# A change to a kernel

A Trainium2 kernel in Tile. Each change is traced through the code before it is run; then its result is given, and at the end why.

## The inputs

From the reference program:

~~~python
D_MODEL = 2048
BATCH = 1
SEQ = 512
DEPTH = 1
CHUNK = 64
D_MIX = D_MODEL
D_CONV = D_MIX // 2
CONV_GROUPS = 8
CONV_WIDTH = 3
D_GLA_V = D_MIX - D_CONV
GLA_HEADS = 4
GLA_DV = D_GLA_V // GLA_HEADS
GLA_DK = GLA_DV // 2
D_GLA_K = GLA_HEADS * GLA_DK
GATE_RANK = 16
GATE_NORMALIZER = 16.0
D_FF = 4 * D_MODEL
EPS = 1e-6
IN_SIZES = (D_CONV, D_CONV, D_CONV, D_GLA_K, D_GLA_K, D_GLA_V, D_GLA_V, GATE_RANK)
D_IN = sum(IN_SIZES)
kernel_name = "hymba_conv_gla_sqrelu_block"
_drawn_inputs = setup_inputs
def setup_inputs(seed: int = 0) -> dict:
    key = jax.random.key(seed)
    ks = jax.random.split(key, 14)
    f32 = jnp.float32
    nrm = lambda k, shape, s: jax.random.normal(k, shape, f32) * s
    gain = lambda k, shape: 1.0 + 0.02 * jax.random.normal(k, shape, f32)
    return {
        "x": jax.random.normal(ks[0], (BATCH, SEQ, D_MODEL), f32),
        "norm1_g": gain(ks[1], (DEPTH, D_MODEL)),
        "w_in": nrm(ks[2], (DEPTH, D_MODEL, D_IN), D_MODEL ** -0.5),
        "w_gate_up": nrm(ks[3], (DEPTH, GATE_RANK, D_GLA_K), GATE_RANK ** -0.5),
        "b_gate": nrm(ks[4], (DEPTH, D_GLA_K), 0.1),
        "conv_w": nrm(ks[5], (DEPTH, D_CONV, CONV_WIDTH), CONV_WIDTH ** -0.5),
        "conv_norm_g": gain(ks[6], (DEPTH, D_CONV)),
        "gla_norm_g": gain(ks[7], (DEPTH, GLA_DV)),
        "w_out": nrm(ks[8], (DEPTH, D_MIX, D_MODEL), D_MIX ** -0.5),
        "norm2_g": gain(ks[9], (DEPTH, D_MODEL)),
        "w_ff1": nrm(ks[10], (DEPTH, D_MODEL, D_FF), D_MODEL ** -0.5),
        "w_ff2": nrm(ks[11], (DEPTH, D_FF, D_MODEL), D_FF ** -0.5),
        "norm_f_g": gain(ks[12], (D_MODEL,)),
    }
def setup_inputs(seed=0):
    import zlib
    import numpy as np
    out = dict(_drawn_inputs(seed))
    spreads = {}
    factors = {'b_gate': 3.608,
     'conv_norm_g': 4.672,
     'gla_norm_g': 7.89,
     'norm2_g': 3.511,
     'norm_f_g': 2.913}
    for name, (base, spread) in spreads.items():
        noise = np.random.default_rng([zlib.crc32(name.encode()), seed]).standard_normal(out[name].shape)
        drawn = base * np.exp(spread * noise) if base else spread * noise
        out[name] = __import__('jax').numpy.asarray(drawn.astype(out[name].dtype))
    for name, factor in factors.items():
        out[name] = (out[name] * factor).astype(out[name].dtype)
    return out
~~~

## The kernel

This version passes the check below. Parts that the changes do not touch are left out, as marked.

~~~python
from contextlib import ExitStack
import concourse.bass as bass
import concourse.tile as tile
from concourse import mybir
from concourse.masks import make_identity
from concourse._compat import with_exitstack
F32 = mybir.dt.float32
F32R = mybir.dt.float32r
AF = mybir.ActivationFunctionType
ALU = mybir.AluOpType
PSUM = bass.MemoryType.PSUM
P = 128
SEQ = 512
D = 2048
NT = SEQ // P
KT = D // P
D_CONV = 1024
NG = 8
HEADS = 4
DK = 128
DV = 256
CHUNK = 64
NCHUNK = SEQ // CHUNK
RANK = 16
D_FF = 4 * D
EPS = 1e-6
UNIT = 1056
HALF = SEQ // 2
NPAIR = D_FF // (2 * P)
FORMS = (1, 5, 7, 3, 6, 2, 4)
RAWS = 4
ORDERS = ((1, 3, 2, 5, 7, 6, 4), (1, 6, 5, 3, 7, 2, 4))
NCB = 6
Q0, K0, V0, O0, A0 = 3072, 3584, 4096, 5120, 6144
@with_exitstack
def hymba_kernel(
    ctx, tc, x, x_t, w_low, w_v, w_pairs, w_feat, w_gate, conv_w, conv_g, g1, g2, gla_g, gf,
    w_out, w_out_tail, w_ff1, w_ff2, w_ff2_short, w_ff2_last, out,
):
    nc = tc.nc
    V, S, T, G = nc.vector, nc.scalar, nc.tensor, nc.gpsimd
    const = ctx.enter_context(tc.tile_pool(name="const", bufs=1))
    act = ctx.enter_context(tc.tile_pool(name="act", bufs=1))
    wp = ctx.enter_context(tc.tile_pool(name="wp", bufs=2))
    front = ctx.enter_context(ExitStack())
    ps = front.enter_context(tc.tile_pool(name="ps", bufs=1, space=PSUM))
    def bank(name, tag="mm"):
        return ps.tile([P, 512], F32, name=name, tag=tag, bufs={"mm": 4, "aux": 2, "one": 2}[tag])
    def const_tile(name, shape, dt=F32):
        return const.tile(shape, dt, name=name, tag=name)
    def unit(src, n, name, pieces=1, before=None):
        raw = wp.tile([P, UNIT], F32, name=f"raw_{name}", tag="raw", bufs=RAWS)
        hi = wp.tile([P, UNIT], F32R, name=f"hi_{name}", tag="hi", bufs=3)
        lo = wp.tile([P, UNIT], F32R, name=f"lo_{name}", tag="lo", bufs=3)
        m = n // pieces
        for p in range(pieces):
            c = slice(p * m, (p + 1) * m)
            if before:
                before(p)
            nc.sync.dma_start(raw[:, c], src[:, c])
            S.copy(hi[:, c], raw[:, c])
            V.tensor_tensor(out=lo[:, c], in0=raw[:, c], in1=hi[:, c].bitcast(F32), op=ALU.subtract)
        return hi, lo
    def mm3(dst, l, r, start, stop):
        T.matmul(dst, l[0], r[0], start=start, stop=False)
        T.matmul(dst, l[0], r[1], start=False, stop=False)
        T.matmul(dst, l[1], r[0], start=False, stop=stop)
    def slot(name, i, shape):
        return act.tile(shape, F32R, name=name, tag=f"s{i}")
    pair_tiles = {}
    def parts(name, kt):
        if kt % 2 == 0 or (name, kt // 2) not in pair_tiles:
            pair_tiles[name, kt // 2] = [
                slot(f"{name}{p}_{kt // 2}", kt // 2 + 8 * n, [P, 2, SEQ]) for n, p in enumerate("hl")
            ]
        return [t[:, kt % 2, :] for t in pair_tiles[name, kt // 2]]
    def split_scaled(src, g, name, kt):
        hi, lo = parts(name, kt)
        S.activation(hi, src, AF.Copy, scale=g)
        V.scalar_tensor_tensor(out=lo, in0=src, scalar=g, in1=hi.bitcast(F32), op0=ALU.mult, op1=ALU.subtract)
        return hi, lo
    def split(src, name, kt, into=None):
        hi, lo = into or parts(name, kt)
        S.copy(hi, src)
        V.tensor_tensor(out=lo, in0=src, in1=hi.bitcast(F32), op=ALU.subtract)
        return hi, lo
    def rsqrt_of(dst, a, pool, name):
        t = pool.tile(list(a.shape), F32, name=f"t_{name}", tag=f"rs_t{a.shape[1]}", bufs=1)
        if a.shape[1] == SEQ:
            S.activation(dst, a, AF.Abs_reciprocal_sqrt)
            for _ in range(2):
                S.activation(t, dst, AF.Square)
                V.scalar_tensor_tensor(out=t, in0=t, scalar=0.5, in1=a, op0=ALU.mult, op1=ALU.mult)
                V.scalar_tensor_tensor(out=dst, in0=t, scalar=1.5, in1=dst, op0=ALU.subtract, op1=ALU.mult)
            return
        S.activation(dst, a, AF.Sqrt)
        V.reciprocal(dst, dst)
        V.scalar_tensor_tensor(out=t, in0=dst, scalar=-0.5, in1=dst, op0=ALU.mult, op1=ALU.mult)
        V.tensor_tensor(out=t, in0=t, in1=a, op=ALU.mult)
        V.scalar_tensor_tensor(out=dst, in0=t, scalar=1.5, in1=dst, op0=ALU.add, op1=ALU.mult)
    def sum_parts(dst, w, hl):
        T.matmul(dst, w, hl[0], start=True, stop=False)
        T.matmul(dst, w, hl[1], start=False, stop=True)
    def mean_eps(a, ss, n):
        V.tensor_scalar(out=a, in0=ss, scalar1=1.0 / n, scalar2=EPS, op0=ALU.mult, op1=ALU.add)
    g1t = const_tile("g1t", [P, KT])
    nc.gpsimd.dma_start(g1t, g1)
    warm = const_tile("warm", [P, 1])
    V.memset(warm, 1.0)
    S.activation(warm, warm, AF.Copy, scale=warm)
    ident = const_tile("ident", [P, P])
    make_identity(nc, ident)
    g2t = const_tile("g2t", [P, KT])
    cgt = const_tile("cgt", [P, NG])
    cwt = const_tile("cwt", [P, 3 * NG])
    for t, s in ((g2t, g2), (cgt, conv_g), (cwt, conv_w)):
# ... lines 117 to 124 left out
    onesr = const_tile("onesr", [P, P], F32R)
# ... lines 126 to 130 left out
        base=0, channel_multiplier=1,
# ... lines 132 to 138 left out
    V.memset(block[CHUNK:, 1:2], 1.0 / 16.0)
    def feature_major(wsrc, src, name, hook=None):
        b = bank(f"fm_{name}")
        for kt in range(KT):
            if kt % 8 == 0:
                h, l = unit(wsrc[:, kt * P : (kt + 8) * P], 1024, f"{name}_{kt}")
            c = slice(kt % 8 * P, (kt % 8 + 1) * P)
            mm3(b, (h[:, c], l[:, c]), src[kt], kt == 0, kt == KT - 1)
            if hook:
                hook(kt)
        return b
    def token_major(src, wsrc, w0, nunit, ncol, ktu, name, put, hook=None, before=None, ready=()):
        bs = [bank(f"tm_{name}{i}") for i in range(NT)]
        last = nunit * ktu - 1
# ... lines 153 to 168 left out
    def load_quarters(src, i0, n, name):
        raws = []
        for q in range(4):
            raw = wp.tile([P, UNIT], F32, name=f"raw_{name}{q}", tag="raw", bufs=RAWS)
            nc.sync.dma_start(raw[:, :n], src[i0 + q])
            raws.append(raw[:, :n])
        return raws
    def split_w(src, n, name):
        hi = wp.tile([P, UNIT], F32R, name=f"hi_{name}", tag="hi", bufs=3)
        lo = wp.tile([P, UNIT], F32R, name=f"lo_{name}", tag="lo", bufs=3)
        S.copy(hi[:, :n], src)
        V.tensor_tensor(out=lo[:, :n], in0=src, in1=hi[:, :n].bitcast(F32), op=ALU.subtract)
        return hi, lo
    def plus(in0, in1, n, name, into=None):
        w = into
        if w is None:
            w = sums[-1].tile([P, 1024], F32, name=f"w_{name}", tag="w", bufs=2)[:, :n]
        V.tensor_tensor(out=w, in0=in0, in1=in1, op=ALU.add)
        return w
# ... lines 188 to 190 left out
        def parts_of(f):
            if f in (5, 6) and 1 not in w:
                w[1] = plus(b11, b12, n, f"{name}5")
                w["early"] = f == 6
            if f == 6:
                w[3] = plus(w[1], b21, n, f"{name}6", None if w["early"] else w[1])
            if f == 4:
                w[4] = plus(w[3], b22, n, f"{name}4", w[3])
            if f == 7:
                w[7] = plus(b11, b21, n, f"{name}7")
            v = {1: b12, 3: b21, 2: b22, 5: w.get(1), 6: w.get(3), 4: w.get(4), 7: w.get(7)}[f]
            return split_w(v, n, f"{name}{f}")
        return parts_of
    keep = front.enter_context(ExitStack())
    kp = keep.enter_context(tc.tile_pool(name="kp", bufs=1))
    kk = kp.tile([P, NT, 512], F32, name="kk", tag="kk")
    alow = kp.tile([P, NT, RANK], F32, name="alow", tag="alow")
    ss1 = kp.tile([P, NT, 2], F32, name="ss1", tag="ss1")
    a1 = kp.tile([P, NT], F32, name="a1", tag="a1")
    r1sq = kp.tile([P, NT], F32, name="r1sq", tag="r1sq")
    def along_free(dst, col, factor, name, pool):
        b = bank(f"{name}_ps", "one")
        d = None
        for i in range(NT + 1):
            if i:
                T.matmul(b[:, (i - 1) * P : i * P], onesg, d, start=True, stop=True)
            if i < NT:
                d = pool.tile([P, P], F32, name=f"{name}_d{i}", tag="diag", bufs=1)
                V.tensor_scalar_mul(d, ident, col[:, i : i + 1])
                yield
        S.activation(dst, b, AF.Copy, scale=factor)
    v_keep = [tc.dram_tile([P, NT, DV], F32, name=f"v_keep{h}") for h in range(HEADS)]
    og_keep = [tc.dram_tile([P, 2, SEQ], F32, name=f"og_keep{h}") for h in range(HEADS)]
    q_keep = [tc.dram_tile([P, 2, SEQ], F32, name=f"q_keep{h}") for h in range(HEADS // 2)]
    cb_keep = [tc.dram_tile([P, 2, SEQ], F32, name=f"cb_keep{h}") for h in range(NCB // 2)]
    u = []
    w_ready = []
    yt = [None] * KT
    banks_taken = [0]
    def next_bank(name):
        tag = ("mm", "mm", "mm", "mm", "aux", "aux", "one", "one")[banks_taken[0] % 8]
        banks_taken[0] += 1
        return bank(name, tag)
    with tc.tile_pool(name="mb", bufs=1) as mb:
        sums.append(mb)
        uforms = [{} for _ in range(KT // 2)]
        xp = [None] * (KT // 2)
        def x_pair(p):
            tag = ("b4", "b4", "w")[p % 3]
            xp[p] = mb.tile([P, 2, SEQ], F32, name=f"xt_{p}", tag=tag, bufs={"b4": 4, "w": 2}[tag])
            return xp[p]
        def load_u(p):
            part = x_pair(p)
            nc.sync.dma_start(part, x_t[:, 2 * p : 2 * p + 2, :])
            for m in range(2):
                S.activation(part[:, m, :], part[:, m, :], AF.Copy, scale=g1t[:, 2 * p + m : 2 * p + m + 1])
                u.append(parts("u", 2 * p + m))
            hi, lo = pair_tiles["u", p]
            S.copy(hi, part)
            V.tensor_tensor(out=lo, in0=part, in1=hi.bitcast(F32), op=ALU.subtract)
        def load_first(kt):
            part = (xp[kt // 2] if kt % 2 else x_pair(kt // 2))[:, kt % 2, :]
            nc.sync.dma_start(part, x_t[:, kt, :])
            S.activation(part, part, AF.Copy, scale=g1t[:, kt : kt + 1])
            u.append(split(part, "u", kt))
        def u_forms(p):
            b = xp[p].rearrange("p a (b c) -> p (a b) c", b=2)
            t75, t63 = (
                mb.tile([P, 2, HALF], F32, name=f"uf{n}_{p}", tag=("q", "t", "x", "v")[p % 2 * 2 + n]) for n in range(2)
# ... lines 260 to 265 left out
            hi, lo = (mb.tile([P, 4, HALF], F32R, name=f"U{q}{p}", tag=f"U{q}{p}") for q in "hl")
# ... lines 267 to 303 left out
        def norm1():
            for i in range(NT):
                for c in range(2):
                    xi = mb.tile([P, D // 2], F32, name=f"x_{i}{c}", tag="b4", bufs=4)
                    nc.gpsimd.dma_start(xi, x[i * P : (i + 1) * P, c * (D // 2) : (c + 1) * (D // 2)])
                    S.activation(xi, xi, AF.Square, accum_out=ss1[:, i, c : c + 1])
                    yield
            V.tensor_reduce(out=a1, in_=ss1, op=ALU.add, axis=mybir.AxisListType.X)
            mean_eps(a1, a1, D)
            rsqrt_of(r1, a1, mb, "r1")
            V.tensor_tensor(out=r1sq, in0=r1, in1=r1, op=ALU.mult)
            yield from along_free(r1b, r1, float(P), "r1b", mb)
        steps1 = norm1()
        def project_v(n):
            dst = {f: next_bank(f"v_{n}{f}") for f in ORDERS[1]}
            had = {}
            def value(f, name, in1, kind):
                t = mb.tile([P, 2, HALF], F32, name=f"{name}_{n}", tag=name)
                V.tensor_tensor(out=t, in0=dst[f].rearrange("p (a b) -> p a b", a=2), in1=in1, op=kind)
                had[name] = t
            def block(f, q, in1, kind):
                t = mb.tile([P, 2, HALF], F32, name=f"c{q}_{n}", tag="b4", bufs=4)
                V.tensor_tensor(out=t, in0=dst[f].rearrange("p (a b) -> p a b", a=2), in1=in1, op=kind)
                nc.gpsimd.dma_start(v_keep[2 * n + q % 2][:, q // 2 * 2 : q // 2 * 2 + 2, :], t)
            for grp in range(2):
                forms = block_forms(w_v, 4 * (2 * n + grp), 1024, f"v{n}{grp}")
                for f in ORDERS[grp]:
# ... lines 331 to 345 left out
                    if f == 1:
                        had["q"] = mb.tile([P, 2, HALF], F32, name=f"q_{n}", tag="q")
# ... lines 348 to 363 left out
        for _ in steps1:
            pass
        def feature_pair(g, name):
            forms = block_forms(w_pairs, 4 * g, 1024, name)
            def product(f, dst, start):
                hi, lo = forms(f)
                for p in range(KT // 2):
                    c = slice(p * P, (p + 1) * P)
                    sh, sl = uforms[p][f]
                    for m, (l, r) in enumerate(((hi, sh), (hi, sl), (lo, sh))):
                        T.matmul(
                            dst[:, :HALF], l[:, c], r, start=start and p == m == 0,
                            stop=p == KT // 2 - 1 and m == 2, skip_group_check=True,
                        )
            def half(tag):
                return mb.tile([P, HALF], F32, name=f"{tag}_{name}", tag=tag)
            ba, bc, bd, bb, be = (next_bank(f"{k}_{name}") for k in "acdbe")
            y = mb.tile([P, 2, SEQ], F32, name=f"y_{name}", tag="b4", bufs=4)
            product(1, ba, True)
            q1 = half("q")
            S.copy(q1, ba[:, :HALF])
            product(5, bc, True)
            q5 = half("x")
            S.copy(q5, bc[:, :HALF])
            product(7, bd, True)
            product(3, bc, False)
            product(6, bb, True)
            u_ = half("t")
            V.tensor_tensor(out=u_, in0=bb[:, :HALF], in1=q1, op=ALU.subtract)
            v_ = half("v")
            V.tensor_tensor(out=v_, in0=bd[:, :HALF], in1=u_, op=ALU.add)
            V.tensor_tensor(out=y[:, 0, :HALF], in0=bc[:, :HALF], in1=u_, op=ALU.add)
            V.tensor_tensor(out=y[:, 0, HALF:], in0=q5, in1=v_, op=ALU.add)
            product(2, ba, False)
            product(4, be, True)
            S.copy(y[:, 1, :HALF], ba[:, :HALF])
            V.tensor_tensor(out=y[:, 1, HALF:], in0=be[:, :HALF], in1=v_, op=ALU.subtract)
            return y
        for g in range(HEADS):
            y = feature_pair(g, f"og{g}")
            V.tensor_tensor(
                out=y, in0=y, in1=r1b.rearrange("p (a b) -> p a b", a=1).to_broadcast([P, 2, SEQ]), op=ALU.mult
            )
            S.activation(y, y, AF.Silu)
            nc.gpsimd.dma_start(og_keep[g], y)
        for g in range(2):
            nc.gpsimd.dma_start(q_keep[g], feature_pair(HEADS + g, f"q{g}"))
        for g in range(NCB // 2):
            nc.gpsimd.dma_start(cb_keep[g], feature_pair(HEADS + 2 + g, f"cb{g}"))
    with tc.tile_pool(name="mix", bufs=1, reuse_waits="tile") as mix:
        def wide(name, tag, bufs=1):
            return mix.tile([P, NT, 512], F32, name=name, tag=tag, bufs=bufs)
        r1sb = mix.tile([P, SEQ], F32, name="r1sb", tag="r1sb")
        eab = mix.tile([P, SEQ], F32, name="eab", tag="eab")
        graw = mix.tile([96, 512], F32, name="graw", tag="cv")
        g3 = mix.tile([96, 512], F32R, name="g3", tag="ca")
        kd = [kk, wide("kk_odd", "kk2")]
        al3 = mix.tile([P, NT, 96], F32R, name="al3", tag="al3")
        alt = mix.tile([96, SEQ], F32R, name="alt", tag="up")
        dec_ps = bank("dec", "one")
        dec = mix.tile([P, HEADS * NCHUNK], F32, name="dec_s", tag="dec_s")
        def gate_alt():
            b = bank("altr", "aux")
            for i in range(NT):
                T.transpose(b[:96, i * P : (i + 1) * P], al3[:, i, :].bitcast(F32), ident)
            S.copy(alt, b[:96, :])
        mag = wide("mag", "og0")
        ls = wide("ls", "og1")
        def gate_in(i):
            b = bank(f"lg_{i}", "aux")
            T.matmul(b, alt[:, i * P : (i + 1) * P], g3, start=True, stop=True)
            S.activation(mag[:, i, :], b, AF.Abs)
            V.tensor_scalar_min(ls[:, i, :], b, 0.0)
        def gate_log():
            S.activation(mag, mag, AF.Exp, scale=-1.0)
            S.activation(mag, mag, AF.Ln, bias=1.0)
            V.tensor_tensor(out=ls, in0=ls, in1=mag, op=ALU.subtract)
        def gate_decay(i):
            hl = [mix.tile([P, 512], F32R, name=f"ls{p}_{i}", tag=f"{'hc'[i % 2]}{p}") for p in "hl"]
# ... lines 443 to 445 left out
            t = mix.tile([P, 512], F32, name=f"ge_{i}", tag="ha")
# ... lines 447 to 462 left out
        def load_head(h):
            vv = mix.tile([P, NT, DV], F32, name=f"vv_{h}", tag="vv", bufs=3)
            nc.gpsimd.dma_start(vv, v_keep[h])
            qt = mix.tile([P, SEQ], F32, name=f"q_{h}", tag="q", bufs=3)
            nc.gpsimd.dma_start(qt, q_keep[h // 2][:, h % 2, :])
            vq[h] = vv, qt
        og = []
        def gate_setup():
# ... lines 471 to 486 left out
            )
        def gates():
            yield from (None,) * 10
            gate_setup()
            yield from (None,) * 6
            gate_alt()
            yield from along_free(eab, a1, float(P) * EPS, "eab", mix)
            V.tensor_copy(g3, graw)
            V.tensor_tensor(out=g3[32:64], in0=graw[32:64], in1=g3[32:64].bitcast(F32), op=ALU.subtract)
            yield from (None,) * 3
            for i in range(NT):
                gate_in(i)
                yield
            gate_log()
            yield from (None,) * 20
            for i in range(NT):
                gate_decay(i)
                yield from (None,) * 4
            og.extend(wide(f"og_{n}", f"og{n}") for n in range(2))
            for h in range(HEADS):
                nc.gpsimd.dma_start(og[h // 2][:, h % 2 * 2 : h % 2 * 2 + 2, :], og_keep[h])
        def gla(h):
            state = [None]
            o = [bank(f"o_{h}{d}", "aux") for d in range(2)]
            if h + 2 < HEADS:
                load_head(h + 2)
            vv, qt = vq[h]
            for c in range(NCHUNK):
                i = c // 2
                kv = bank(f"kv_{c}{h}", "one")
                T.matmul(
                    kv[:, :DV], kd[c % 2][:, i, h * DK : (h + 1) * DK], vv[:, i, :],
                    start=True, stop=True,
                )
                st = mix.tile([P, DV], F32, name=f"st_{c}{h}", tag="st", bufs=4)
                if c == 0:
                    V.tensor_copy(st, kv[:, :DV])
                else:
                    V.scalar_tensor_tensor(
                        out=st, in0=state[0], scalar=dec[:, h * NCHUNK + c : h * NCHUNK + c + 1],
                        in1=kv[:, :DV], op0=ALU.mult, op1=ALU.add,
                    )
                state[0] = st
                yield from (None,) * 4
                t = slice(c * CHUNK, (c + 1) * CHUNK)
                for d in range(2):
                    T.matmul(
                        o[d][:, t], st[:, d * P : (d + 1) * P], qt[:, t], start=True, stop=True,
                        skip_group_check=True,
                    )
            sq = [mix.tile([P, SEQ], F32, name=f"osq_{h}{d}", tag=f"hs{d}") for d in range(2)]
            for d in range(2):
                S.activation(sq[d], o[d], AF.Square)
            V.tensor_tensor(out=sq[0], in0=sq[0], in1=sq[1], op=ALU.add)
            hl = [mix.tile([P, SEQ], F32R, name=f"os{p}_{h}", tag=f"h{p}") for p in "hl"]
            split(sq[0], None, None, hl)
            yield from (None,) * 8
            m = bank(f"om_{h}", "one")
            sum_parts(m, onesr, hl)
            a = mix.tile([P, SEQ], F32, name=f"oa_{h}", tag="ha")
            V.scalar_tensor_tensor(out=a, in0=m, scalar=0.5 / DK, in1=eab, op0=ALU.mult, op1=ALU.add)
            rs = mix.tile([P, SEQ], F32, name=f"ors_{h}", tag="hs1")
            rsqrt_of(rs, a, mix, f"o{h}")
            for d in range(2):
                k = 2 * h + d
                g = og[k // 4][:, k % 4, :]
                t = mix.tile([P, SEQ], F32, name=f"oy_{k}", tag="hs0")
                V.scalar_tensor_tensor(
                    out=t, in0=o[d], scalar=glag[:, d : d + 1], in1=rs, op0=ALU.mult, op1=ALU.mult
                )
                V.tensor_tensor(out=g, in0=t, in1=g, op=ALU.mult)
            yield
        yraw = []
        def conv(j, hook, hook_last):
            if j % 4 == 0:
                yraw.append(wide(f"y_{j}", "yr", bufs=2))
            if j < NCB:
                cb = mix.tile([P, SEQ], F32, name=f"cb_{j}", tag="cb", bufs=2)
                nc.gpsimd.dma_start(cb, cb_keep[j // 2][:, j % 2, :])
            n = 2 * j + max(0, j - NCB)
            b = feature_major(w_feat[n], u, f"cc{j}", hook)
            cc = mix.tile([P, SEQ], F32, name=f"cc_{j}", tag="cc")
            V.tensor_tensor(out=cc, in0=b, in1=r1sb, op=ALU.mult)
            b = feature_major(w_feat[n + 1], u, f"ch{j}", hook)
            up = mix.tile([P, SEQ + 2], F32, name=f"up_{j}", tag="up")
            V.memset(up[:, 0:2], 0.0)
            V.tensor_tensor(out=up[:, 2:], in0=b, in1=cc, op=ALU.mult)
            cv = mix.tile([P, SEQ], F32, name=f"cv_{j}", tag="cv")
            w = lambda k: cwt[:, 3 * j + k : 3 * j + k + 1]
            S.activation(cv, up[:, 0:SEQ], AF.Copy, scale=w(0))
            for k in (1, 2):
                V.scalar_tensor_tensor(
                    out=cv, in0=up[:, k : k + SEQ], scalar=w(k), in1=cv, op0=ALU.mult, op1=ALU.add
                )
            if j >= NCB:
                cb = feature_major(w_feat[n + 2], u, f"cb{j}", hook_last)
            V.tensor_tensor(out=cv, in0=cb, in1=cv, op=ALU.mult)
            sq = mix.tile([P, SEQ], F32, name=f"csq_{j}", tag="cc")
            S.activation(sq, cv, AF.Square)
            hl = [mix.tile([P, SEQ], F32R, name=f"cs{p}_{j}", tag=f"c{p}") for p in "hl"]
            split(sq, None, None, hl)
            def norm():
                m = bank(f"cm_{j}", "one")
                sum_parts(m, onesr, hl)
                a = mix.tile([P, SEQ], F32, name=f"ca_{j}", tag="ca")
                V.tensor_tensor(out=a, in0=m, in1=eab, op=ALU.add)
                rs = mix.tile([P, SEQ], F32, name=f"crs_{j}", tag="up")
                rsqrt_of(rs, a, mix, f"c{j}")
                V.scalar_tensor_tensor(
                    out=yraw[j // 4][:, j % 4, :], in0=cv, scalar=cgt[:, j : j + 1], in1=rs,
                    op0=ALU.mult, op1=ALU.mult,
                )
            return norm
        def y_conv(j):
            yt[8 + j] = split(yraw[j // 4][:, j % 4, :], "y", 8 + j)
        def y_last(kt):
            if kt < 8:
                yt[kt] = split(og[kt // 4][:, kt % 4, :], "y", kt)
            elif kt < 15:
                y_conv(kt - 8)
            if kt in (5, 9):
                w_ready.append(unit(w_out[len(w_ready)], 1024, f"ready{kt}"))
        def all_steps():
            yield from gates()
            for h in range(HEADS):
                yield from gla(h)
                yield from (None,) * 6
        steps = all_steps()
        norm = None
        for j in range(NG):
            calls = [0]
            def hook(kt):
                if calls[0] == 18 and norm:
                    norm()
                calls[0] += 1
                next(steps, None)
            norm = conv(j, hook, y_last if j == NG - 1 else hook)
            if j == NG - 2:
                for _ in steps:
                    pass
        norm()
        y_conv(NG - 1)
    keep.close()
    a_keep = [tc.dram_tile([7, P, 4, HALF], F32, name=f"a_keep{q}") for q in range(8)]
    a_parts = {q: [tc.dram_tile([4, P, 4, HALF], F32R, name=f"a_{e}{q}") for e in "hl"] for q in range(0, 8, 2)}
    a_last = tc.dram_tile([2, P, 4, HALF], F32, name="a_last")
    c_keep = [[tc.dram_tile([P, 2, HALF], F32, name=f"c_keep{n}{q}") for q in range(4)] for n in range(4)]
    sums.append(ctx.enter_context(tc.tile_pool(name="wt", bufs=1, reuse_waits="tile")))
    hf = ctx.enter_context(tc.tile_pool(name="hf", bufs=1))
    late = ExitStack()
    res = late.enter_context(tc.tile_pool(name="res", bufs=1))
    chunks = [slice(0, 512), slice(512, 1024), slice(1024, 1536), slice(1536, 1792), slice(1792, 2048)]
    xs = [
        [res.tile([P, c.stop - c.start], F32, name=f"xr_{n}{i}", tag=f"x{n}{i}") for i in range(NT)]
        for n, c in enumerate(chunks)
    ]
    for n, c in enumerate(chunks):
        for i in range(NT):
            nc.gpsimd.dma_start(xs[n][i], x[i * P : (i + 1) * P, c])
    ss2 = const_tile("ss2", [P, NT, 5])
    r2 = const_tile("r2", [P, NT])
    wide_forms = {}
    hforms = [{} for _ in range(KT // 2)]
    PLACES = {7: 0, 5: 1, 3: 2, 1: 3, 6: 5, 2: 6, 4: 7}
    def h_pair(p, pool):
        h = pool.tile([P, 8, HALF], F32, name=f"h_{p}", tag="h", bufs=1)
# ... lines 653 to 665 left out
        V.tensor_tensor(out=h[:, 5, :], in0=h[:, 3, :], in1=h[:, 1, :], op=ALU.subtract)
        V.tensor_tensor(out=h[:, 2, :], in0=h[:, 6, :], in1=h[:, 5, :], op=ALU.subtract)
        if p < 4:
            if p == 0:
                for n, f in enumerate(FORMS):
                    wide_forms[f] = [
                        hf.tile([P, 4, HALF], F32R, name=f"S{q}{f}", tag=f"h{2 * n + m}") for m, q in enumerate("hl")
# ... lines 673 to 678 left out
        for e, (a, b) in enumerate(((0, 4), (5, 8))):
            hi, lo = (
                act.tile([P, 4, HALF], F32R, name=f"S{q}{p}{e}", tag=f"s{2 * (p - 4) + e + 8 * m}")
# ... lines 682 to 690 left out
    with tc.tile_pool(name="n2", bufs=1) as n2:
        def out_chunk(n, wsrc, w0, nunit, ncol, ktu, hook, ready=()):
            def put(i, b):
                xc = xs[n][i]
                V.tensor_tensor(out=xc, in0=b[:, :ncol], in1=xc, op=ALU.add)
                sq = bank(f"sq2_{n}{i}", "one")
                S.activation(sq[:, :ncol], xc, AF.Square, accum_out=ss2[:, i, n : n + 1])
                for c in range(chunks[n].start, chunks[n].stop, HALF):
                    keep_x = c_keep[c % 1024 // HALF][i // 2 * 2 + c // 1024]
                    nc.gpsimd.dma_start(keep_x[:, i % 2, :], xc[:, c - chunks[n].start :][:, :HALF])
            token_major(yt, wsrc, w0, nunit, ncol, ktu, f"op{n}", put, hook, None, ready)
        def pairs_at(at):
            return lambda j: [h_pair(p, n2) for p in at.get(j, ())]
# ... lines 704 to 712 left out
        a2 = n2.tile([P, NT], F32, name="a2", tag="a2")
        V.tensor_reduce(out=a2, in_=ss2, op=ALU.add, axis=mybir.AxisListType.X)
# ... lines 715 to 717 left out
        V.tensor_tensor(out=r2, in0=r2, in1=a2, op=ALU.mult)
        V.tensor_tensor(out=r2, in0=r2, in1=r2, op=ALU.mult)
    late.close()
    front.close()
    fb = ctx.enter_context(tc.tile_pool(name="fb", bufs=1, space=PSUM, reuse_waits="tile"))
    def fbank(name):
        return fb.tile([P, 512], F32, name=name, tag="fb", bufs=8)
    stage = ctx.enter_context(tc.tile_pool(name="stage", bufs=1, reuse_waits="tile"))
    PLACE = {1: 0, 2: 1, 4: 2, 7: 3, 5: 4, 6: 5, 3: 6}
    first = [(hf, f"h{n}") for n in range(14)]
    second = [(act, f"s{k + 8 * m}") for e in range(2) for k in range(e, 8, 2) for m in range(2)]
    def in_slot(slot, name, dt=F32R):
        return slot[0].tile([P, 4, HALF], dt, name=name, tag=slot[1])
    aforms = {}
    raw_forms = {}
    def form_load(blk, grp, k):
        f = ORDERS[grp][k]
        if grp == 0 and PLACE[f] > 2:
            aforms[blk, 0, f] = [in_slot(first[2 * k + e], f"a{'hl'[e]}{blk}0{f}") for e in range(2)]
            for dst, src in zip(aforms[blk, 0, f], a_parts[2 * blk]):
                nc.gpsimd.dma_start(dst, src[PLACE[f] - 3])
            return
        m = 2 if (blk, grp) == (3, 1) else 4
        name = f"st_{blk}{grp}{f}"
        raw = stage.tile([P, 4, HALF], F32, name=name, tag="st", bufs=4)
        nc.gpsimd.dma_start(raw[:, :m, :], a_keep[2 * blk + grp][PLACE[f]][:, :m, :])
        raw_forms[blk, grp, k] = raw
    def form_split(blk, grp, k):
        f = ORDERS[grp][k]
        raw = raw_forms[blk, grp, k]
# ... lines 748 to 755 left out
        V.tensor_tensor(out=lo[:, :m, :], in0=raw[:, :m, :], in1=hi[:, :m, :].bitcast(F32), op=ALU.subtract)
        aforms[blk, grp, f] = hi, lo
    AGENDA_FIRST = (
# ... lines 759 to 761 left out
    AGENDA = (
# ... lines 763 to 771 left out
        for p, _, what, g, k in sorted(todo, key=lambda t: t[:2]):
            agenda.setdefault((8 * blk - 2 + p // 7, p % 7), []).append((what, blk, g, k))
    def on_agenda(*key):
        for what, *args in agenda.get(key, ()):
            what(*args)
    with tc.tile_pool(name="f1", bufs=1, reuse_waits="tile") as f1:
        for g in range(NPAIR):
            forms = block_forms(w_ff1, 4 * g, 1024, f"f1_{g}") if g else first_forms
            def product(f, dst, start, pairs=range(8)):
                if g or f not in ready:
                    ready[f] = forms(f)
# ... lines 783 to 794 left out
            def half(name, bufs=2):
                return f1.tile([P, HALF], F32, name=f"{name}_{g}", tag=name, bufs=bufs)
            ba, bc, bd, bb, be = (fbank(f"f1{k}_{g}") for k in "acdbe")
            y = f1.tile([P, 8, HALF], F32, name=f"y_{g}", tag="y", bufs=2)
# ... lines 799 to 843 left out
            hi = stage.tile([P, 4, HALF], F32R, name=f"yh_{g}", tag="st", bufs=4)
# ... lines 845 to 850 left out
    with tc.tile_pool(name="ff", bufs=1, reuse_waits="tile") as ff:
        def product2(blk, grp, f, m, dst, hi, lo):
            ah, al = aforms[blk, grp, f]
            for k in range(m):
                c = slice(k * HALF, (k + 1) * HALF)
                for i in range(2):
                    t = slice(i * P, (i + 1) * P)
                    d = dst[:, i * HALF : (i + 1) * HALF]
                    for e, (l, r) in enumerate(((ah, hi), (ah, lo), (al, hi))):
                        T.matmul(
                            d, l[:, k, t], r[:, c], start=grp == k == i == e == 0,
                            stop=grp == 1 and k == m - 1 and e == 2, skip_group_check=True,
                        )
        def evict(blk, n, f, dst, had):
            p = dst[f].rearrange("p (a b) -> p a b", a=2)
            def value(name, in0, in1, kind, bufs):
                t = ff.tile([P, 2, HALF], F32, name=f"{name}_{blk}{n}", tag=name[0], bufs=bufs)
                V.tensor_tensor(out=t, in0=in0, in1=in1, op=kind)
                return t
            def block(q, in0, in1, kind):
                t = value(f"c{q}", in0, in1, kind, 4)
                for i in range(2):
                    k = q // 2 * 2 + i
                    S.activation(t[:, i, :], t[:, i, :], AF.Copy, scale=r2[:, k : k + 1])
                nc.gpsimd.dma_start(c_keep[n][q], t, accum_op=ALU.add)
            if f == 1:
                had["q"] = ff.tile([P, 2, HALF], F32, name=f"q_{blk}{n}", tag="q", bufs=1)
# ... lines 878 to 892 left out
        def load_x(n):
            for i in range(NT):
                for c in range(2):
                    nc.gpsimd.dma_start(x3t[i][c][:, n, :], c_keep[n][i // 2 * 2 + c][:, i % 2, :])
# ... lines 897 to 919 left out
        slots = first + second[:7]
        taken = [0]
        def next_slot(name):
            taken[0] += 1
            return in_slot(slots[taken[0] - 1], name)
        def pair_split(src, name):
            hi, lo = next_slot(f"{name}h"), next_slot(f"{name}l")
            S.copy(hi, src)
            V.tensor_tensor(out=lo, in0=src, in1=hi.bitcast(F32), op=ALU.subtract)
            return hi, lo
        w2 = {}
        def last_weights(n):
            for j in range(2):
                raw = wp.tile([P, UNIT], F32, name=f"raw_e{n}{j}", tag="raw", bufs=RAWS)
                nc.sync.dma_start(raw[:, :1024], w_ff2_last[2 * n + j])
                hi, lo = pair_split(raw[:, :1024].rearrange("p (a b) -> p a b", a=4), f"w{n}{j}")
                for e in range(2):
                    w2[n, 2 * j + e] = [t[:, 2 * e : 2 * e + 2, :].rearrange("p a b -> p (a b)") for t in (hi, lo)]
# ... lines 938 to 941 left out
        for g in range(2):
            raw = stage.tile([P, 4, HALF], F32, name=f"st_e{g}", tag="st", bufs=4)
# ... lines 944 to 949 left out
        gft = [stage.tile([P, 4, HALF], F32, name=f"gft{c}", tag="st", bufs=4) for c in range(2)]
# ... lines 951 to 954 left out
        ss3 = ff.tile([P, NT, 4], F32, name="ss3", tag="ss3")
        def flat(t, n):
            return t[n // 2][:, 2 * (n % 2) : 2 * (n % 2) + 2, :].rearrange("p a b -> p (a b)")
        for i in range(NT):
# ... lines 959 to 961 left out
            for n in order:
# ... lines 963 to 969 left out
                sq = ff.tile([P, 2, HALF], F32, name=f"sq3_{n}{i}", tag="c", bufs=4)
# ... lines 971 to 973 left out
            a3 = ff.tile([P, 1], F32, name=f"a3_{i}", tag="a3", bufs=2)
            r3 = ff.tile([P, 1], F32, name=f"r3_{i}", tag="r3", bufs=2)
# ... lines 976 to 982 left out
            V.scalar_tensor_tensor(
                out=x3[3], in0=x3[3], scalar=r3, in1=flat(gft, 3), op0=ALU.mult, op1=ALU.mult
            )
            for n in (2, 0, 3, 1):
                nc.sync.dma_start(out[t, cs[n]], x3[n])
def laid_out(inputs):
    import numpy as np
    get = lambda n: np.ascontiguousarray(inputs[n])
    def units(w, ktu, ncol):
        k, n = w.shape
        w = w.reshape(k // (P * ktu), ktu, P, n // ncol, ncol).transpose(3, 0, 2, 1, 4)
        return np.ascontiguousarray(w).reshape(-1, P, ktu * ncol)
    w = get("w_in")[0]
    t0 = np.concatenate([w[:, A0:], w[:, K0:V0]], axis=1)
    feat = []
    for j in range(NG):
        for base in (D_CONV, 2 * D_CONV) + (0,) * (j >= NCB):
            feat.append(w[:, base + j * P : base + (j + 1) * P])
    wo = np.concatenate([get("w_out")[0][1024:], get("w_out")[0][:1024]])
    ff2 = get("w_ff2")[0]
    def quarters(w, m):
        w = w.reshape(m, 2, P, 2, 4, HALF).transpose(4, 1, 3, 2, 0, 5).reshape(4, 4, P, m * HALF)
        return w[:, [1, 0, 2, 3]]
    f2 = np.stack([quarters(ff2[1024 * q : 1024 * (q + 1)], 4) for q in range(7)])
    f2_full = np.concatenate([f2[:6].reshape(3, 2, 4, 4, P, 1024).transpose(0, 2, 1, 3, 4, 5).reshape(-1, P, 1024),
                              f2[6].reshape(-1, P, 1024)])
    def feature_pairs(w):
        n = w.shape[1] // (2 * P)
        w = w.reshape(8, 2, P, n, 2, P).transpose(3, 1, 4, 2, 0, 5).reshape(n, 4, P, 8 * P)
        return np.ascontiguousarray(w[:, [1, 0, 2, 3]]).reshape(4 * n, P, 8 * P)
    wv = w[:, V0:O0].reshape(2, 4, 2, P, 2, 2, HALF).transpose(4, 0, 2, 5, 3, 1, 6).reshape(4, 4, P, 4 * HALF)
    return {
        "x": get("x")[0],
        "x_t": get("x")[0].T.reshape(KT, P, SEQ).transpose(1, 0, 2),
        "w_low": units(t0, 4, 264),
        "w_v": np.ascontiguousarray(wv[:, [1, 0, 2, 3]]).reshape(-1, P, 4 * HALF),
        "w_pairs": feature_pairs(np.concatenate([w[:, O0:A0], w[:, Q0:K0], w[:, : NCB * P]], axis=1)),
        "w_feat": units(np.concatenate(feat, axis=1), 16, 128),
        "w_gate": np.concatenate([get("w_gate_up")[0], get("b_gate")], axis=0),
        "conv_w": get("conv_w")[0].reshape(NG, P, 3).transpose(1, 0, 2).reshape(P, 3 * NG),
        "conv_g": get("conv_norm_g")[0].reshape(NG, P).T,
        "g1": get("norm1_g")[0].reshape(KT, P).T,
        "g2": get("norm2_g")[0].reshape(KT, P).T,
        "gla_g": get("gla_norm_g")[0].reshape(2, P).T,
        "gf": get("norm_f_g")[None],
        "w_out": units(wo[:, :1536], 2, 512),
        "w_out_tail": units(wo[:, 1536:], 4, HALF),
        "w_ff1": feature_pairs(get("w_ff1")[0]),
        "w_ff2": f2_full,
        "w_ff2_short": quarters(ff2[7168:7680], 2).reshape(-1, P, 512),
        "w_ff2_last": units(ff2[7680:], 2, 512),
    }
def build(nc, shapes):
    args = [nc.dram_tensor(f"in_{n}", s, F32, kind="ExternalInput").ap() for n, s in shapes.items()]
    args.append(nc.dram_tensor("out_0", (SEQ, D), F32, kind="ExternalOutput").ap())
    with tile.TileContext(nc) as tc:
        hymba_kernel(tc, *args)
def kernel(**inputs):
    import numpy as np
    import concourse.bacc as bacc
    from concourse.bass_utils import run_bass_kernel_spmd
    arrays = {n: np.ascontiguousarray(a) for n, a in laid_out(inputs).items()}
    nc = bacc.Bacc("TRN2", target_bir_lowering=False, num_devices=1, dynamic_dma_scratch_size=8192)
    build(nc, {n: a.shape for n, a in arrays.items()})
    r = run_bass_kernel_spmd(nc, [{f"in_{n}": a for n, a in arrays.items()}], core_ids=[0])
    return r.results[0]["out_0"][None]
~~~

## The check

Each version is built for the chip and then run in the instruction-level simulator with its race detector on. The run must end, and the outputs must be finite and agree with the reference within bounds. A version can fail by a data race, a semaphore race, a deadlock, NaN or inf, wrong values, a read of memory that it has not written, or a refusal by the build. The simulator fills memory that was never written with NaN and refuses most reads of bytes that still belong to an earlier tile. Tile gives a tile its slot at its first write; tiles of one tag take their slots in the order in which the code first writes them, while other ready work may be reordered; a deadlock over slots is found when the kernel is built. The race detector takes semaphore waits and drains, with what follows from them, as order. Queue order serves between TensorE's matmuls and transposes, except in the row-tile case below; on another engine it does not order a compute instruction's write after an earlier compute instruction's read, whatever the distance. It also counts as data races, when nothing orders them, two engines on one PSUM bank and 32-partition quadrant, reads included; two matmuls from different row tiles of one tiling mode into one bank and quadrant; and two Pool instructions in which different Q7 cores both read or both write the same 16 partitions, the cores being counted from each operand's start partition. A wait on an engine's compute instruction covers its earlier compute instructions. Most reads of SBUF or PSUM bytes last written under another tensor's name are refused, padding included.

## Change 1, to the kernel above

~~~diff
--- before.py
+++ after.py
@@ -30,7 +30,7 @@
 FORMS = (1, 5, 7, 3, 6, 2, 4)
 RAWS = 4
 ORDERS = ((1, 3, 2, 5, 7, 6, 4), (1, 6, 5, 3, 7, 2, 4))
-NCB = 6
+NPRE = 2
 Q0, K0, V0, O0, A0 = 3072, 3584, 4096, 5120, 6144
 @with_exitstack
 def hymba_kernel(
@@ -88,10 +88,9 @@
         t = pool.tile(list(a.shape), F32, name=f"t_{name}", tag=f"rs_t{a.shape[1]}", bufs=1)
         if a.shape[1] == SEQ:
             S.activation(dst, a, AF.Abs_reciprocal_sqrt)
-            for _ in range(2):
-                S.activation(t, dst, AF.Square)
-                V.scalar_tensor_tensor(out=t, in0=t, scalar=0.5, in1=a, op0=ALU.mult, op1=ALU.mult)
-                V.scalar_tensor_tensor(out=dst, in0=t, scalar=1.5, in1=dst, op0=ALU.subtract, op1=ALU.mult)
+            S.activation(t, dst, AF.Square)
+            V.scalar_tensor_tensor(out=t, in0=t, scalar=-0.5, in1=a, op0=ALU.mult, op1=ALU.mult)
+            V.scalar_tensor_tensor(out=dst, in0=t, scalar=1.5, in1=dst, op0=ALU.add, op1=ALU.mult)
             return
         S.activation(dst, a, AF.Sqrt)
         V.reciprocal(dst, dst)
@@ -222,7 +221,8 @@
     v_keep = [tc.dram_tile([P, NT, DV], F32, name=f"v_keep{h}") for h in range(HEADS)]
     og_keep = [tc.dram_tile([P, 2, SEQ], F32, name=f"og_keep{h}") for h in range(HEADS)]
     q_keep = [tc.dram_tile([P, 2, SEQ], F32, name=f"q_keep{h}") for h in range(HEADS // 2)]
-    cb_keep = [tc.dram_tile([P, 2, SEQ], F32, name=f"cb_keep{h}") for h in range(NCB // 2)]
+    cb_keep = [tc.dram_tile([P, 2, SEQ], F32, name=f"cb_keep{h}") for h in range(NG // 2)]
+    ch_keep = [[tc.dram_tile([P, 2, SEQ], F32, name=f"{n}_keep{h}") for h in range(NPRE // 2)] for n in ("cc", "ch")]
     u = []
     w_ready = []
     yt = [None] * KT
@@ -399,27 +399,36 @@
             S.copy(y[:, 1, :HALF], ba[:, :HALF])
             V.tensor_tensor(out=y[:, 1, HALF:], in0=be[:, :HALF], in1=v_, op=ALU.subtract)
             return y
-        for g in range(HEADS):
-            y = feature_pair(g, f"og{g}")
+        def times_r1(y):
             V.tensor_tensor(
                 out=y, in0=y, in1=r1b.rearrange("p (a b) -> p a b", a=1).to_broadcast([P, 2, SEQ]), op=ALU.mult
             )
+        for g in range(HEADS):
+            y = feature_pair(g, f"og{g}")
+            times_r1(y)
             S.activation(y, y, AF.Silu)
             nc.gpsimd.dma_start(og_keep[g], y)
-        for g in range(2):
-            nc.gpsimd.dma_start(q_keep[g], feature_pair(HEADS + g, f"q{g}"))
-        for g in range(NCB // 2):
-            nc.gpsimd.dma_start(cb_keep[g], feature_pair(HEADS + 2 + g, f"cb{g}"))
+        g0 = HEADS
+        for n in range(2):
+            for g in range(NPRE // 2):
+                y = feature_pair(g0, f"c{'ch'[n]}{g}")
+                times_r1(y)
+                nc.gpsimd.dma_start(ch_keep[n][g], y)
+                g0 += 1
+        for keep_to in (*q_keep, *cb_keep):
+            nc.gpsimd.dma_start(keep_to, feature_pair(g0, f"p{g0}"))
+            g0 += 1
     with tc.tile_pool(name="mix", bufs=1, reuse_waits="tile") as mix:
         def wide(name, tag, bufs=1):
             return mix.tile([P, NT, 512], F32, name=name, tag=tag, bufs=bufs)
         r1sb = mix.tile([P, SEQ], F32, name="r1sb", tag="r1sb")
         eab = mix.tile([P, SEQ], F32, name="eab", tag="eab")
-        graw = mix.tile([96, 512], F32, name="graw", tag="cv")
-        g3 = mix.tile([96, 512], F32R, name="g3", tag="ca")
+        temps = wide("temps", "yr", 2)
+        graw = temps[:96, 0, :]
+        g3 = temps[:96, 1, :].bitcast(F32R)
         kd = [kk, wide("kk_odd", "kk2")]
         al3 = mix.tile([P, NT, 96], F32R, name="al3", tag="al3")
-        alt = mix.tile([96, SEQ], F32R, name="alt", tag="up")
+        alt = temps[:96, 2, :].bitcast(F32R)
         dec_ps = bank("dec", "one")
         dec = mix.tile([P, HEADS * NCHUNK], F32, name="dec_s", tag="dec_s")
         def gate_alt():
@@ -557,20 +566,27 @@
                 V.tensor_tensor(out=g, in0=t, in1=g, op=ALU.mult)
             yield
         yraw = []
-        def conv(j, hook, hook_last):
+        def conv(j, hook, hook_last, before_last):
             if j % 4 == 0:
                 yraw.append(wide(f"y_{j}", "yr", bufs=2))
-            if j < NCB:
-                cb = mix.tile([P, SEQ], F32, name=f"cb_{j}", tag="cb", bufs=2)
-                nc.gpsimd.dma_start(cb, cb_keep[j // 2][:, j % 2, :])
-            n = 2 * j + max(0, j - NCB)
-            b = feature_major(w_feat[n], u, f"cc{j}", hook)
+            cb = mix.tile([P, SEQ], F32, name=f"cb_{j}", tag="cb", bufs=2)
+            nc.gpsimd.dma_start(cb, cb_keep[j // 2][:, j % 2, :])
             cc = mix.tile([P, SEQ], F32, name=f"cc_{j}", tag="cc")
-            V.tensor_tensor(out=cc, in0=b, in1=r1sb, op=ALU.mult)
-            b = feature_major(w_feat[n + 1], u, f"ch{j}", hook)
             up = mix.tile([P, SEQ + 2], F32, name=f"up_{j}", tag="up")
             V.memset(up[:, 0:2], 0.0)
+            if j < NPRE:
+                nc.gpsimd.dma_start(cc, ch_keep[0][j // 2][:, j % 2, :])
+                nc.gpsimd.dma_start(up[:, 2:], ch_keep[1][j // 2][:, j % 2, :])
+                yield from (None,) * 8
+                b = up[:, 2:]
+            else:
+                n = 2 * (j - NPRE)
+                b = feature_major(w_feat[n], u, f"cc{j}", hook)
+                V.tensor_tensor(out=cc, in0=b, in1=r1sb, op=ALU.mult)
+                before_last()
+                b = feature_major(w_feat[n + 1], u, f"ch{j}", hook_last)
             V.tensor_tensor(out=up[:, 2:], in0=b, in1=cc, op=ALU.mult)
+            yield
             cv = mix.tile([P, SEQ], F32, name=f"cv_{j}", tag="cv")
             w = lambda k: cwt[:, 3 * j + k : 3 * j + k + 1]
             S.activation(cv, up[:, 0:SEQ], AF.Copy, scale=w(0))
@@ -578,25 +594,25 @@
                 V.scalar_tensor_tensor(
                     out=cv, in0=up[:, k : k + SEQ], scalar=w(k), in1=cv, op0=ALU.mult, op1=ALU.add
                 )
-            if j >= NCB:
-                cb = feature_major(w_feat[n + 2], u, f"cb{j}", hook_last)
+                yield
             V.tensor_tensor(out=cv, in0=cb, in1=cv, op=ALU.mult)
             sq = mix.tile([P, SEQ], F32, name=f"csq_{j}", tag="cc")
             S.activation(sq, cv, AF.Square)
             hl = [mix.tile([P, SEQ], F32R, name=f"cs{p}_{j}", tag=f"c{p}") for p in "hl"]
+            yield
             split(sq, None, None, hl)
-            def norm():
-                m = bank(f"cm_{j}", "one")
-                sum_parts(m, onesr, hl)
-                a = mix.tile([P, SEQ], F32, name=f"ca_{j}", tag="ca")
-                V.tensor_tensor(out=a, in0=m, in1=eab, op=ALU.add)
-                rs = mix.tile([P, SEQ], F32, name=f"crs_{j}", tag="up")
-                rsqrt_of(rs, a, mix, f"c{j}")
-                V.scalar_tensor_tensor(
-                    out=yraw[j // 4][:, j % 4, :], in0=cv, scalar=cgt[:, j : j + 1], in1=rs,
-                    op0=ALU.mult, op1=ALU.mult,
-                )
-            return norm
+            yield from (None,) * 8
+            m = bank(f"cm_{j}", "one")
+            sum_parts(m, onesr, hl)
+            a = mix.tile([P, SEQ], F32, name=f"ca_{j}", tag="ca")
+            V.tensor_tensor(out=a, in0=m, in1=eab, op=ALU.add)
+            rs = mix.tile([P, SEQ], F32, name=f"crs_{j}", tag="up")
+            rsqrt_of(rs, a, mix, f"c{j}")
+            V.scalar_tensor_tensor(
+                out=yraw[j // 4][:, j % 4, :], in0=cv, scalar=cgt[:, j : j + 1], in1=rs,
+                op0=ALU.mult, op1=ALU.mult,
+            )
+            yield
         def y_conv(j):
             yt[8 + j] = split(yraw[j // 4][:, j % 4, :], "y", 8 + j)
         def y_last(kt):
@@ -606,25 +622,38 @@
                 y_conv(kt - 8)
             if kt in (5, 9):
                 w_ready.append(unit(w_out[len(w_ready)], 1024, f"ready{kt}"))
+        def in_turn(*gens):
+            for g in gens:
+                yield from g
         def all_steps():
-            yield from gates()
+            ahead = in_turn(*(conv(j, None, None, None) for j in range(NPRE)))
+            for _ in gates():
+                next(ahead, None)
+                yield
+            yield from ahead
             for h in range(HEADS):
                 yield from gla(h)
                 yield from (None,) * 6
         steps = all_steps()
-        norm = None
-        for j in range(NG):
-            calls = [0]
-            def hook(kt):
-                if calls[0] == 18 and norm:
-                    norm()
-                calls[0] += 1
+        rest = [iter(())]
+        calls = [0]
+        def hook(kt):
+            calls[0] += 1
+            next(steps, None)
+            if calls[0] % 2:
                 next(steps, None)
-            norm = conv(j, hook, y_last if j == NG - 1 else hook)
-            if j == NG - 2:
-                for _ in steps:
+            next(rest[0], None)
+        def flush():
+            for g in (steps, rest[0]):
+                for _ in g:
                     pass
-        norm()
+        for j in range(NPRE, NG):
+            last = j == NG - 1
+            g = conv(j, hook, y_last if last else hook, flush if last else lambda: None)
+            next(g)
+            rest[0] = g
+        for _ in rest[0]:
+            pass
         y_conv(NG - 1)
     keep.close()
     a_keep = [tc.dram_tile([7, P, 4, HALF], F32, name=f"a_keep{q}") for q in range(8)]
@@ -995,9 +1024,10 @@
     w = get("w_in")[0]
     t0 = np.concatenate([w[:, A0:], w[:, K0:V0]], axis=1)
     feat = []
-    for j in range(NG):
-        for base in (D_CONV, 2 * D_CONV) + (0,) * (j >= NCB):
+    for j in range(NPRE, NG):
+        for base in (D_CONV, 2 * D_CONV):
             feat.append(w[:, base + j * P : base + (j + 1) * P])
+    pairs = [w[:, O0:A0], *(w[:, c : c + NPRE * P] for c in (D_CONV, 2 * D_CONV)), w[:, Q0:K0], w[:, : NG * P]]
     wo = np.concatenate([get("w_out")[0][1024:], get("w_out")[0][:1024]])
     ff2 = get("w_ff2")[0]
     def quarters(w, m):
@@ -1016,7 +1046,7 @@
         "x_t": get("x")[0].T.reshape(KT, P, SEQ).transpose(1, 0, 2),
         "w_low": units(t0, 4, 264),
         "w_v": np.ascontiguousarray(wv[:, [1, 0, 2, 3]]).reshape(-1, P, 4 * HALF),
-        "w_pairs": feature_pairs(np.concatenate([w[:, O0:A0], w[:, Q0:K0], w[:, : NCB * P]], axis=1)),
+        "w_pairs": feature_pairs(np.concatenate(pairs, axis=1)),
         "w_feat": units(np.concatenate(feat, axis=1), 16, 128),
         "w_gate": np.concatenate([get("w_gate_up")[0], get("b_gate")], axis=0),
         "conv_w": get("conv_w")[0].reshape(NG, P, 3).transpose(1, 0, 2).reshape(P, 3 * NG),
~~~

### Trace

1. The hunks, in order.
 - Constant `NCB = 6` becomes `NPRE = 2`.
 - `rsqrt_of`, 512-wide branch: one Newton step instead of two; tag `rs_t512`.
 - DRAM tiles: `cb_keep` grows from 3 to 4; `ch_keep` is new, 2 lists of 1 tile.
 - `mb` part: `times_r1` is factored out; the pair groups become og 0-3, cc 4, ch 5, q 6-7, cb 8-11.
 - `mix` part: `temps`, tag `yr` (2 slots), now holds `graw`, `g3` and `alt`, which used tags `cv`, `ca` and `up`.
 - `conv` becomes a generator. `cb`, `cc`, `up` and the memset of `up[:, 0:2]` stand before the projections; the norm is inlined. Tags `cb` (2), `cc`, `up`, `cv`, `ca`, `ch`, `cl` (1 each).
 - The driver: `ahead` steps conv 0 and 1 beside `gates()`; `hook` steps `steps` and `rest[0]`; the main loop covers j = 2..7.
 - `laid_out`: `feat` holds j = 2..7 with two bases; `pairs` is reordered.

2. Newton step. `t = -0.5 * dst*dst * a`, then `dst = (t + 1.5) * dst`, which is the usual step with positive sign. Two of the old steps each flipped the sign and so cancelled. One step now keeps it positive. The remaining error is about 1.5 times the square of the table's relative error. The Trainium skill does not give this function's accuracy, so a small numeric risk is left.

3. Do the weight groups match the order of use? `pairs` has O0:A0 (1024 columns, groups 0-3), 256 of cc (4), 256 of ch (5), Q0:K0 (512, groups 6-7), and 1024 of cb (8-11). The code takes `g0` = 4, 5, then 6..11 over `(*q_keep, *cb_keep)`. These match. `feat` has 12 entries of 128 columns and `n = 2 * (j - NPRE)` reads 0..11. These match too.

4. r1 scaling. The old path multiplied only cc by `r1sb`; ch was used raw, and ch times cc was the product. The new early path applies `times_r1`, that is `r1b`, to both cc and ch. The contents of `r1sb` are set in left-out lines. If `r1sb` is r1 squared (as `r1sq` suggests), the old product was ch·cc·r1², and the new one is the same. `r1b` is finished before this by `for _ in steps1`. No contradiction appears in the printed lines.

5. `temps` on tag `yr`, 2 slots. The tiles are `temps`, `y_0` and `y_4`. `y_4` is first written in the norm of conv 4, after the gates' last read of `g3` and `alt`. Row ranges `[:96, 0]`, `[:96, 1]` and `[:96, 2]` are disjoint. `g3` is written by `V.tensor_copy(g3, graw)` before `gate_in` reads it, and `alt` by `S.copy(alt, ...)`. Both outputs are F32R views. The writes of `graw` are in left-out lines of `gate_setup`. By slot order this closes.

6. Order in which the code traces the driver. The first loop trip is j = 2 with `rest[0]` empty. `next(g)` runs conv(2) to its first `yield`, which for j >= NPRE stands after `V.tensor_tensor(out=up[:, 2:], ...)`. On the way it issues:
 - the DMA into `cb_2`;
 - `V.memset(up[:, 0:2], 0.0)`, the first write of `up_2`, tag `up`, 1 slot;
 - `feature_major(w_feat[0], u, "cc2", hook)`.

 `hook` is called after the `mm3` of kt = 0, so after the memset. Its `next(steps)` enters `gates()`, reaches the first of ten yields, and `next(ahead, None)` starts conv(0).

7. conv(0), first step: the DMA into `cb_0`, `V.memset(up[:, 0:2])`, which is the first write of `up_0`, then the DMAs into `cc_0` and `up_0[:, 2:]`. Tag `up` has therefore the first-write order `up_2`, `up_0`. The tag has no `bufs`, so the pool's `bufs=1` holds. `up_0` gets the slot only once every accessor of `up_2` is done.

8. Who reads `up_2`? `S.activation(cv, up[:, 0:SEQ], ...)` into `cv_2` and the two `scalar_tensor_tensor` lines after it, all behind the first `yield` of conv(2). They are traced when `next(rest[0])` resumes that generator, in the hooks of conv(3). Could they run early, since ready work may be reordered? Only if `cv_2` can get the slot of tag `cv`.

9. Order on tag `cv`, 1 slot. conv(0) takes 8 steps at `yield from (None,) * 8`, a ninth for the product, and the tenth traces the first write of `cv_0`. `hook` advances `steps` twice on odd calls and once on even ones: calls 1..7 give 2+1+2+1+2+1+2 = 11 steps. The first ten steps of `gates()` are plain yields, so nothing ends `ahead` early. `cv_0` is thus traced by call 7 of conv(2)'s 32 calls. `cv_2` is traced only from conv(3). The order is `cv_0` before `cv_2`.

10. Joining the two tags:
 - the memset of `up_0` waits for the release of `up_2`;
 - that release waits for `S.activation(cv_2, up_2)`;
 - the write of `cv_2` waits for its turn behind `cv_0` and for the release of `cv_0`;
 - `cv_0` is computed from `up_0`.

 This is a closed cycle. Could moving the gate tiles out of `up` and `cv` open it? No, they are not part of it. Could a second slot exist? None of the tiles on `up` or `cv` passes `bufs`.

11. A second cycle of the same kind lies at j = 3. `memset(up_3)` is traced while conv(2) stands at its first yield. `crs_2`, also tag `up`, is traced later, so it needs the release of `up_3`. `up_3` is released after `cv_3` is computed. `cv_3` needs the release of `cv_2`, whose last reader is the `scalar_tensor_tensor` with `in1=rs`, that is `crs_2`. This closes as well, and repeats for later j.

12. Was this absent before? The old `conv` wrote `up_j` after both `feature_major` calls, and `norm()` for j-1 ran at call 18, during the second one. `crs_{j-1}` therefore preceded `up_j` on the tag. Moving the memset ahead of the projections reverses that order.

13. Tag `cb`, 2 slots: `cb_2`, `cb_0`, `cb_1`. `cb_1` waits for `cb_2`, which is read with `cv_2`; conv(1) comes before `cv_2` in tag `cv`. This is a further cycle with the same cause.

14. Weighing. The weight layout and the slot sharing of `temps` look right, and the single Newton step leaves a small numeric doubt. The slot cycle of step 10 depends on no timing, only on the traced order of first writes with one slot per tag, and it is met when slots are assigned in the build, before any value is computed. The forecast is a deadlock over the slots of `up` and `cv`.

Verdict before the run: it deadlocks (chance of passing: 4 in 100).

### Result

The version deadlocked.

~~~text
DeadlockException: Deadlock detected!
Tile up_0_4483 (needed by I-4484, InstMemset from kernel.py::576) is waiting for a slot of tag 'up' of pool 'mix' (bufs=1); all of that tag's slots are held by up_2_4467.
Tile cb_1_4605 (needed by I-4606, InstDMACopy from kernel.py::573) is waiting for a slot of tag 'cb' of pool 'mix' (bufs=2); all of that tag's slots are held by cb_0_4480, cb_2_4464.
Tile og_1_4849 (needed by I-4852, InstDMACopy from kernel.py::516) is waiting for a slot of tag 'og1' of pool 'mix' (bufs=1); all of that tag's slots are held by ls_4463.
Tile vv_3_5086 (needed by I-5087, InstDMACopy from kernel.py::474) is waiting for a slot of tag 'vv' of pool 'mix' (bufs=3); all of that tag's slots are held by vv_0_4514, vv_1_4518, vv_2_4856.
Tile q_3_5088 (needed by I-5089, InstDMACopy from kernel.py::476) is waiting for a slot of tag 'q' of pool 'mix' (bufs=3); all of that tag's slots are held by q_0_4516, q_1_4520, q_2_4858.
Tile fm_cc4_5013 (needed by I-5020, InstMatmult from kernel.py::65) is waiting for a slot of tag 'mm' of pool 'ps' (bufs=4); all of that tag's slots are held by fm_cc2_4469, fm_cc3_4742, fm_ch2_4620, fm_ch3_4904.
Tile hi_ch4_8_5187 (needed by I-5190, InstTensorCopy from kernel.py::61) is waiting for a slot of tag 'hi' of pool 'wp' (bufs=3); all of that tag's slots are held by hi_cc4_0_5015, hi_cc4_8_5073, hi_ch4_0_5139.
Tile raw_ch5_8_5414 (needed by I-5417, InstDMACopy from kernel.py::60) is waiting for a slot of tag 'raw' of pool 'wp' (bufs=4); all of that tag's slots are held by raw_cc5_0_5246, raw_cc5_8_5304, raw_ch4_8_5186, raw_ch5_0_5366.
If the tiles on a line above must be live at the same time, raise bufs= for their tag or give some of them another tag.
  line 1076, in kernel: build(nc, {n: a.shape for n, a in arrays.items()})
  line 1068, in build: with tile.TileContext(nc) as tc:
~~~

## Trying a fix

Steps 10 and 13 found it: `up_0_4483`, the memset of line 576, waits on `up_2_4467`, and `cb_1_4605` on `cb_0_4480` and `cb_2_4464`. A repair must put conv 2's first writes on these tags, and on `cc`, behind conv 1's norm; moving both projections ahead does so.

~~~diff
--- before.py
+++ after.py
@@ -570,4 +570,9 @@
             if j % 4 == 0:
                 yraw.append(wide(f"y_{j}", "yr", bufs=2))
+            if j >= NPRE:
+                n = 2 * (j - NPRE)
+                bc = feature_major(w_feat[n], u, f"cc{j}", hook)
+                before_last()
+                b = feature_major(w_feat[n + 1], u, f"ch{j}", hook_last)
             cb = mix.tile([P, SEQ], F32, name=f"cb_{j}", tag="cb", bufs=2)
             nc.gpsimd.dma_start(cb, cb_keep[j // 2][:, j % 2, :])
@@ -581,9 +586,5 @@
                 b = up[:, 2:]
             else:
-                n = 2 * (j - NPRE)
-                b = feature_major(w_feat[n], u, f"cc{j}", hook)
-                V.tensor_tensor(out=cc, in0=b, in1=r1sb, op=ALU.mult)
-                before_last()
-                b = feature_major(w_feat[n + 1], u, f"ch{j}", hook_last)
+                V.tensor_tensor(out=cc, in0=bc, in1=r1sb, op=ALU.mult)
             V.tensor_tensor(out=up[:, 2:], in0=b, in1=cc, op=ALU.mult)
             yield
~~~

The 32 hooks of conv 2 advance `steps` 48 times; conv 1's norm is step 42, so `cc_2` no longer separates `cc_1` from `csq_1`. Later convs finish by call 12 of the next. Two `mm` banks per conv fit four slots. Left: `cs_2` spans the fourth `gate_decay` on `ch` and `cl`, a cycle only if the left-out lines use bank `one`; also the single Newton step. A pass is likelier than not. Chance of passing: 77 in 100.

The patched version was refused by the build.

~~~text
DOES NOT COMPILE: [INTERNAL_ERROR] [NCC_INLA001] Unhandled exception with message: === BIR verification failed ===
Reason: Instruction output is consumed by FP32r matmult I-4611 but is not rounded to FP32r
Instruction: I-4506
Opcode: DMACopy
Instruction Source: (DMACopy: I-4506)Source Kernel "kernel:"File "kernel.py",line 483
Output index: 0
Argument AP:
Access Pattern: [[2048,17],[1,512]]
Offset: 0
Memory Location: {temps_4457}@SB<0,133856>(128x8192)#Internal DebugInfo: <temps_4457||[128, 4, 512]>
[cut]
~~~

### A second try, on top of the first

The deadlock is gone: scheduling finished, and a fault it hid now shows. The message says DMACopy I-4506 writes `temps_4457` at offset 0, 17 rows of 512, and FP32r matmul I-4611 consumes that location. Offset 0 is `graw = temps[:96, 0, :]`; the DMA likely stands in left-out `gate_setup`. The matmul is likely `T.matmul(b, alt..., g3, ...)`, whose operands are rows 1 and 2 of the same tile. The check goes by memory location, so disjoint rows do not separate them. Change 1 set this off by merging `graw`, `g3` and `alt` into `temps`. `graw` needs its own F32 tile; the second `yr` slot is idle until `y_0` and takes it without extra space. `g3` and `alt` stay together in an F32R tile.

~~~diff
--- before.py
+++ after.py
@@ -424,10 +424,10 @@
         r1sb = mix.tile([P, SEQ], F32, name="r1sb", tag="r1sb")
         eab = mix.tile([P, SEQ], F32, name="eab", tag="eab")
-        temps = wide("temps", "yr", 2)
-        graw = temps[:96, 0, :]
-        g3 = temps[:96, 1, :].bitcast(F32R)
+        temps = mix.tile([P, NT, 512], F32R, name="temps", tag="yr", bufs=2)
+        graw = mix.tile([96, 512], F32, name="graw", tag="yr", bufs=2)
+        g3 = temps[:96, 1, :]
         kd = [kk, wide("kk_odd", "kk2")]
         al3 = mix.tile([P, NT, 96], F32R, name="al3", tag="al3")
-        alt = temps[:96, 2, :].bitcast(F32R)
+        alt = temps[:96, 2, :]
         dec_ps = bank("dec", "one")
         dec = mix.tile([P, HEADS * NCHUNK], F32, name="dec_s", tag="dec_s")
~~~

Only `S.copy(alt, ...)` and the two `g3` writes, all F32R, now reach the matmul's tile. On `yr` the first writes run `graw`, `temps`, `y_0`, `y_4`. The last read of `graw` is traced in gate step 21, just before conv 0's norm writes `y_0`, and waits for no `y` tile, so no slot cycle arises. Left are the single Newton step, and left-out `gate_setup` lines that might write `g3` unrounded; both look unlikely to fail. Chance of passing: 84 in 100.

The patched version passed the check.

The first patch alone, which moves the projections, got past the slot deadlock and was refused by the build; splitting `graw` off was not tried alone, and the patched version was not run on a chip. The patch cures both faults; it gives up tracing the load of `cb` and the scaling of `cc` before the second projection. "A repair must" is too strong: `cb` has two slots, and the deadlock message also offers more slots or another tag. Line 483, which the refusal gives for I-4506, falls in the left-out lines of `gate_setup` when the lines are counted; that I-4611 is the matmul of `gate_in` is likely, but not shown.

## Why change 1 failed

The check's statement gives the first rule: tiles of one tag are first written in code order, so a one-slot tag must not place a tile before one that its own release needs. The old kernel kept this by tracing `up` after both projections.

Tag `cc` needs the same care. Sixteen hooks advance `steps` 24 times, and conv(1) writes `cc_1` at step 22 and `csq_1` at step 33. Had `cc_2` stayed between the projections, `csq_1` would wait for `cc_2`, whose reader writes `up_2`; `up_2` stands behind `crs_1`, which needs `csq_1` (not run).

The second rule comes from the build's refusal: data that a DMA brings from a kernel input into a tile that an FP32r matmul consumes must be rounded to FP32r by that DMA, and an unrounded write of this kind elsewhere in the same tile is charged too. Before the change `graw`, `g3` and `alt` were three tiles, so the raw F32 data lay apart from both matmul operands. The printed writes of `g3` and `alt` went through F32R views already, so the second patch meets the build's check on the tile and does not change the values that the matmul reads.

On a chip. The build stops while the instructions are being ordered, so no program exists and nothing reaches a chip.

The trace in hindsight. Steps 6 to 10 decided the deadlock and hold.
The trace never orders tag `cc`, which closes a ring of its own: `up_2` is filled from `cc_2`, which stands behind `cc_0`, `csq_0` and `cc_1`, and the reader of `cc_0` writes `up_0`. The message lists `fm_cc2_4469` as still held, which fits a write of `cc_2` that never ran.
Step 13, "`cb_1` waits for `cb_2`" and "a further cycle": there are two slots, held by `cb_0` and `cb_2`, and freeing `cb_0` would do. That line follows from the `up` ring.
Step 12, "at call 18": the counter reads 18 on the 19th call.
Step 11's second ring holds. The patched version lacks it, since `up_3` is written after both projections.
Step 5, "By slot order this closes", and step 14, "look right", asked only about slots and disjoint rows. The build refused `temps` as an FP32r operand's tile that also took unrounded data.
The pass keeps the single Newton step of step 2 and the scaling of step 4, so it settles both for this check.

To carry over. When a tile's first write is moved ahead of a call whose hooks trace other generators, list the new first-write order of every one-slot tag they share. Then check that no earlier tile's release needs a later tile, and count all slots before calling a multi-slot tag a ring. When tiles are merged, check the dtype of every writer as well as the rows: keep raw F32 data out of a tile that an FP32r matmul reads.
